# A change to a kernel

A Trainium2 kernel in raw Bass. Each change is traced through the code before it is run; then its result is given, and at the end why.

## The inputs

From the reference program:

~~~python
D_MODEL = 1024
BATCH = 1
SEQ = 512
DEPTH = 1
D_MIX = D_MODEL
D_A = D_MIX // 2
D_B = D_MIX - D_A
N_HEADS_A = 8
HEAD_DIM_A = D_A // N_HEADS_A
N_GROUPS_B = 8
GROUP_DIM_B = D_B // N_GROUPS_B
CHUNK = 128
CONV_WIDTH = 31
D_IN = 2 * D_A + 2 * D_B
D_FF = -(-8 * D_MODEL // (3 * 256)) * 256
N_MOD = 6
EPS = 1e-6
DEPTH_2 = 2
HEAD_DIM = 64
FOX_HEADS = 8
NSA_HEADS = 8
NSA_KV_GROUPS = 2
NSA_GROUP_SIZE = NSA_HEADS // NSA_KV_GROUPS
CMP_BLOCK = 32
CMP_STRIDE = 16
SLC_BLOCK = 64
N_SELECT = 16
WINDOW = 512
Q_BLOCK = 128
POOL_WINDOWS = (2, 4, 8, 16)
POOL_GROUP = D_MODEL // len(POOL_WINDOWS)
FFN_HIDDEN = -(-8 * D_MODEL // (3 * 256)) * 256
RMS_EPS = 1e-6
NEG_INF = -1e30
BIG = 1e30
N_EVEN = (DEPTH_2 + 1) // 2
N_ODD = DEPTH_2 // 2
MIX_WIDTH = (FOX_HEADS + NSA_HEADS) * HEAD_DIM
KV_DIM = NSA_KV_GROUPS * HEAD_DIM
IN_COLS = sum(IN_SIZES)
_drawn_inputs = setup_inputs
def setup_inputs(seed=0):
    out = dict(first_inputs(seed))
    for name, value in second_inputs(seed + 1).items():
        if name != "x":
            out[name + "_2"] = value
    return out
def setup_inputs(seed=0):
    import zlib
    import numpy as np
    out = dict(_drawn_inputs(seed))
    spreads = {}
    factors = {'b_in': 4.644, 'a_ln_g': 4.483, 'a_ln_b': 8.0, 'b_conv_b': 4.27, 'b_gn_b': 6.684}
    for name, (base, spread) in spreads.items():
        noise = np.random.default_rng([zlib.crc32(name.encode()), seed]).standard_normal(out[name].shape)
        drawn = base * np.exp(spread * noise) if base else spread * noise
        out[name] = __import__('jax').numpy.asarray(drawn.astype(out[name].dtype))
    for name, factor in factors.items():
        out[name] = (out[name] * factor).astype(out[name].dtype)
    return out
~~~

## The kernel

This version passes the check below. Parts that the changes do not touch are left out, as marked.

~~~python
from contextlib import ExitStack
import numpy as np
import concourse.bass as bass
from concourse import mybir
F32 = mybir.dt.float32
F32R = mybir.dt.float32r
ALU = mybir.AluOpType
ACT = mybir.ActivationFunctionType
P = 128
S = 512
D = 1024
C = D // P
TC = S // P
DA = D // 2
CA = DA // P
HA = 8
GB = 8
TAPS = 31
FF = 2816
CF = FF // P
KH = CF // 2
NH = 8
DH = 64
NCMP = (S // 16) - 1
# ... lines 25 to 31 stand in the diff
_SIZES = [("c", 8), ("ada_b", 64), ("norm1", 8), ("norm2", 8), ("normf", 8), ("b_in", 16), ("gn_g", 4),
          ("gn_b", 4), ("conv_b", 4), ("conv_w", 4 * 32), ("conv_1", TAPS), ("on_a", 4), ("on_b", 4), ("norm_g2", 64),
          ("pool_s", 8)]
COL = {}
_at = 0
for _n, _w in _SIZES:
    COL[_n] = _at
    _at += _w
# ... lines 40 to 48 stand in the diff
ROUND, N0, O0 = {}, {}, {}
LAG = 3
_r, _b, _o = R_P1 + 4, 16, 2 + 16
for _n in ("w_out", "ffi0", "ffo0", "att5", "att6", "att_out", "ffi1", "ffo1", "pool", "ffi2", "ffo2"):
    ROUND[_n], N0[_n], O0[_n] = _r, _b, _o
# ... lines 54 to 56 left out
def build_program(nc, xT, vec, ada_w, w_in, w_out, ffi, ffo, ln_rows, ws, bs, att_w, att_out, bf, pe, w1, w2,
                  pool_w, f2i, f2o, outT):
    ctx = ExitStack()
    with ctx:
        def sb(name, shape, dt=F32):
            return ctx.enter_context(nc.sbuf_tensor(name, shape, dt))
        def sem(name):
            return ctx.enter_context(nc.semaphore(name))
        RAW = [sb(f"raw{i}", [P, KH * P]) for i in range(4)]
        WH = [sb(f"w_hi{i}", [P, KH * P], F32R) for i in range(2)]
        WL = [sb(f"w_lo{i}", [P, KH * P], F32R) for i in range(2)]
# ... lines 68 to 71 left out
        HH = sb("h_hi", [P, C, S], F32R)
        with ExitStack() as sub:
            HS = sub.enter_context(nc.sbuf_tensor("h_scratch", [P, C, S], F32))
        HL = sb("h_lo", [P, C, S], F32R)
        TMP = sb("tmp", [P, 2, S])
# ... lines 77 to 82 left out
        CACT = sb("c_act", [P, C])
        ONE = sb("ones", [P, P])
# ... lines 85 to 91 stand in the diff
        RQ0 = DG
        PS = [ctx.enter_context(nc.psum_tensor(f"bank{i}", [P, S], F32)) for i in range(2)]
        QB = ctx.enter_context(nc.psum_tensor("bank23", [P, 2, S], F32))
        TB = ctx.enter_context(nc.psum_tensor("bank45", [P, 2, S], F32))
        PS += [QB[:, 0, :], QB[:, 1, :], TB[:, 0, :], TB[:, 1, :]]
        PS += [ctx.enter_context(nc.psum_tensor(f"bank{i}", [P, S], F32)) for i in (6, 7)]
        NS, RB, RB2 = PS[6], PS[7], PS[5]
        GL = sb("lead_gain", [P, C])
        with ExitStack() as life:
            def lb(name, shape, dt=F32):
                return life.enter_context(nc.sbuf_tensor(name, shape, dt))
            U = lb("u_act", [P, CA, S])
            V = lb("v_act", [P, CA, S])
            Y = lb("y_pad", [P, CA, S + TAPS])
            SIG = lb("sig", [P, S])
            CV = lb("conv", [P, CA, S])
# ... lines 108 to 111 left out
            YA = V
# ... lines 113 to 117 left out
            R32 = lb("r32", [P, 3, 32])
            AAC = lb("ada_acc", [P, 2, D])
# ... lines 120 to 124 left out
        with ExitStack() as life:
            def lb2(name, shape, dt=F32):
                return life.enter_context(nc.sbuf_tensor(name, shape, dt))
            with ExitStack() as sub:
                W1B = sub.enter_context(nc.sbuf_tensor("w1b", [P, 2, CMPB, DH], F32))
            AH = lb2("ao_hi", [P, C, S], F32R)
            AL = lb2("ao_lo", [P, C, S], F32R)
# ... lines 132 to 166 left out
        with ExitStack() as life:
            def lb3(name, shape, dt=F32):
                return life.enter_context(nc.sbuf_tensor(name, shape, dt))
# ... lines 170 to 172 left out
            RQ = M[:, 0, :]
            SXM, SMM = HS[:, 6, :], HS[:, 7, :]
# ... lines 175 to 192 stand in the diff
                    LT = t_
                elif name == "shift_halves":
                    SHL = t_
            LBI = t_[:, :]
# ... lines 197 to 199 left out
        whi, wlo, mm = sem("w_hi_ready"), sem("w_lo_ready"), sem("block_multiplied")
        ev = [sem(f"bank{i}_evacuated") for i in range(2)]
        raw_used = sem("raw_block_used")
        ld_ada = [sem(f"ada_block_loaded{i}") for i in range(4)]
        ada_used = sem("ada_block_added")
        ld_late = [sem(f"late_ada_loaded{i}") for i in range(2)]
        late_mul, late_used = sem("late_ada_multiplied"), sem("late_ada_added")
        ada_sum = sem("ada_vector_summed")
        ada_row, ada_flat = sem("ada_rows_summed"), sem("ada_rows_in_sbuf")
# ... lines 209 to 217 left out
        n_rb = sem("norm_broadcast")
        n_sq = sem("norm_squares")
        n_used = sem("norm_squares_summed")
        n_acc = sem("norm_running_sum")
        n_t = sem("normed_chunk")
        n_hi = sem("normed_chunk_hi")
        n_lo = sem("normed_chunk_lo")
# ... lines 225 to 237 left out
        class Norm:
            def __init__(self, count, turn, at, n_acc_):
# ... lines 240 to 246 stand in the diff
                 ("r4", C, 1, C, C, 0, 0))
        nj, at = {}, [0] * 6
        for q, (k, *counts) in enumerate(kinds):
            nj[k] = Norm(q + 1, q + 1 - (q > [n for n, *_ in kinds].index("q2")), at, counts[2])
            at = [a + b for a, b in zip(at, counts)]
        def split_hi(n, par, s, kc, rnd, first=False, count=1):
            nc.scalar.wait_ge(ld[s], 16 * (rnd + 1))
            if not first:
                nc.scalar.wait_ge(mm, n - 1)
            nc.scalar.activation(WH[par][:, 0:kc * P], RAW[s][:, 0:kc * P], ACT.Copy).then_inc(whi, count)
        def split_lo(n, par, s, kc, count=1):
            nc.vector.wait_ge(whi, n + 1)
            nc.vector.tensor_tensor(WL[par][:, 0:kc * P], RAW[s][:, 0:kc * P],
                                    WH[par][:, 0:kc * P].bitcast(F32), ALU.subtract).then_inc(wlo, count)
        def groups(eng, count, uniform, body, first=0):
# ... lines 262 to 278 left out
        def phase_splits(name, eng, step, evac, hold=False, first=0):
# ... lines 280 to 296 left out
        def block(n, par, kc, hi, lo, k0, bank, start, stop, ready=None, between=None):
            pe_ = nc.tensor
            pe_.wait_ge(wlo, n + 1)
            for k in range(kc):
                if ready is not None:
                    pe_.wait_ge(n_lo, ready + k + 1)
                w_h, w_l = WH[par][:, k * P:(k + 1) * P], WL[par][:, k * P:(k + 1) * P]
                pe_.matmul(bank[:, :], w_h, hi[:, k0 + k, :], start=start and k == 0, stop=False)
                pe_.matmul(bank[:, :], w_h, lo[:, k0 + k, :], start=False, stop=False)
                last = pe_.matmul(bank[:, :], w_l, hi[:, k0 + k, :], start=False, stop=stop and k == kc - 1)
# ... lines 307 to 313 stand in the diff
                block(n + 4 * g + t, t % 2, C, hi, lo, 0, PS[t % 2], True, True)
            def part(t, w, h_, l_, k):
                w_h, w_l = WH[w][:, k * P:(k + 1) * P], WL[w][:, k * P:(k + 1) * P]
                pe_.matmul(PS[t][:, :], w_h, h_[:, k, :], start=k == 0, stop=False)
                pe_.matmul(PS[t][:, :], w_h, l_[:, k, :], start=False, stop=False)
                return pe_.matmul(PS[t][:, :], w_l, h_[:, k, :], start=False, stop=k == C - 1)
            def shift_sums(t):
                if t == 0:
                    pe_.wait_ge(lead_sh, 2)
                for k in range(C):
                    for e, w in enumerate((WH[t], WL[t])):
                        m = pe_.matmul(PS[2][:, 2 * t:2 * t + 2], w[:, k * P:(k + 1) * P], SHL[:, k, :],
                                       start=t == 0 and k == 0 and e == 0, stop=t == 1 and k == C - 1 and e == 1,
                                       skip_group_check=True)
                return m
            for t in range(2):
                pe_.wait_ge(ev[t], cnt)
                pe_.wait_ge(wlo, n + t + 1)
                for k in range(C):
                    if t == 0:
                        pe_.wait_ge(lead_lo, k + 1)
                    part(t, t, LH, LL, k)
# ... lines 336 to 342 stand in the diff
                        pe_.wait_ge(ev[0], cnt + 1)
                        pe_.wait_ge(wlo, n + 3)
                    pe_.wait_ge(n_lo, ready + step + 1)
                    m = part(0, 0, hi, lo, step)
                    if step == C - 1:
                        m.then_inc(mm, 1)
                if step >= LAG:
                    if step == LAG:
                        pe_.wait_ge(ev[1], cnt + 1)
# ... lines 352 to 359 stand in the diff
            pe_, n = nc.tensor, N0[name]
            def part(t, k):
                w_h, w_l = WH[t][:, k * P:(k + 1) * P], WL[t][:, k * P:(k + 1) * P]
                pe_.matmul(PS[t][:, :], w_h, HH[:, k, :], start=k == 0, stop=False)
                pe_.matmul(PS[t][:, :], w_h, HL[:, k, :], start=False, stop=False)
                return pe_.matmul(PS[t][:, :], w_l, HH[:, k, :], start=False, stop=k == C - 1)
            for step in range(C + LAG):
                if step < C:
                    if step == 0:
                        pe_.wait_ge(ev[0], O0[name] // 2)
                        pe_.wait_ge(wlo, n + 1)
# ... lines 371 to 390 left out
        def pe_down(name, hid_ready, behind_first=None):
# ... lines 392 to 402 left out
            with nc.tensor.Fori(0 if behind_first is None else 1, G[name]) as g:
                for t in range(4):
                    down(g, t)
        def pe_sum(nj_):
# ... lines 407 to 412 stand in the diff
            for i in range(TC):
                nc.tensor.matmul(NS[:, i:i + 1], ACC[:, i * P:(i + 1) * P], ONE[:, 0:1], start=i == 0, stop=False,
                                 skip_group_check=True)
            nc.tensor.wait_ge(n_sq, nj_.sq + C)
# ... lines 417 to 419 left out
            m.then_inc(n_used, 1)
        def pe_bcast(nj_, bank=None):
            nc.tensor.wait_ge(n_dg, nj_.turn)
            nc.tensor.matmul((RB if bank is None else bank)[:, :], ONE[:, :], DG, start=True, stop=True).then_inc(n_rb, 1)
# ... lines 424 to 437 left out
        def dve_mean(nj_, width):
            nc.vector.wait_ge(n_used, nj_.used + 1)
            nc.vector.tensor_scalar(STAT[:, 0:4], NS[:, 0:4], 1.0 / width, EPS, ALU.mult, ALU.add).then_inc(n_ms, 1)
        def dve_diag(nj_, width, mean=True):
            if mean:
                dve_mean(nj_, width)
            diag(nj_, 4)
# ... lines 445 to 466 left out
        def pool_rsqrt(nj_):
            nc.gpsimd.wait_ge(n_ms, nj_.count)
            nc.gpsimd.tensor_tensor(STAT[:, 4:8], STAT[:, 0:4], NHALF[:, 0:4], ALU.pow).then_inc(n_rs, 1)
# ... lines 470 to 472 left out
        def sq_p1(k):
            return (U if k < CA else V)[:, k % CA, :]
        def sq_m(k):
            return M[:, k, :]
        def act_squares(nj_, K, src, ready, dst):
            for k in range(K):
                ready(k)
                nc.scalar.activation(dst(k), src(k), ACT.Square).then_inc(n_sq, 1)
        def pool_sum(nj_, K, sq):
            nc.gpsimd.wait_ge(n_sq, nj_.sq + 1)
            for k in range(1, K):
                nc.gpsimd.wait_ge(n_sq, nj_.sq + k + 1)
                if k > 1:
                    nc.gpsimd.wait_ge(n_acc, nj_.acc + k - 1)
                nc.gpsimd.tensor_tensor(ACC, sq(k), sq(0) if k == 1 else ACC, ALU.add).then_inc(n_acc, 1)
        def act_parts(nj_, K, k0=0, shift=None, behind=None):
            for k in range(K):
                nc.scalar.wait_ge(n_t, nj_.t + k + 1)
                if shift is None:
                    nc.scalar.activation(HH[:, k0 + k, :], TMP[:, k % 2, :], ACT.Copy).then_inc(n_hi, 1)
                else:
                    nc.scalar.activation(HH[:, k0 + k, :], TMP[:, k % 2, :], ACT.Identity,
                                         bias=shift(k)).then_inc(n_hi, 1)
                if behind is not None:
                    behind(k)
        def dve_parts(nj_, K, src, gain, k0=0, shift=None, bank=None, between=None, before_low=None):
            nc.vector.wait_ge(n_rb, nj_.turn)
            def low(k):
                nc.vector.wait_ge(n_hi, nj_.hi + k + 1)
                hi = HH[:, k0 + k, :].bitcast(F32)
                if shift is None:
                    nc.vector.tensor_tensor(HL[:, k0 + k, :], TMP[:, k % 2, :], hi, ALU.subtract).then_inc(n_lo, 1)
                else:
                    nc.vector.scalar_tensor_tensor(HL[:, k0 + k, :], TMP[:, k % 2, :], shift(k), hi, ALU.add,
                                                   ALU.subtract).then_inc(n_lo, 1)
            for k in range(K):
                if k >= 2:
                    nc.vector.wait_ge(n_lo, nj_.lo + k - 1)
                nc.vector.scalar_tensor_tensor(TMP[:, k % 2, :], src(k), gain(k),
                                               (RB if bank is None else bank)[:, :], ALU.mult, ALU.mult).then_inc(n_t, 1)
                if k == 1 and before_low is not None:
                    before_low()
                if k >= 1:
                    low(k - 1)
                if between is not None:
                    between(k)
            low(K - 1)
        def vcol(name, k):
            return VEC[:, COL[name] + k:COL[name] + k + 1]
        def dve_clear_acc(nj_):
            nc.vector.memset(ACC, 0.0).then_inc(n_acc, 1)
        def dve_gated(nj_, name, m, b, gate0, last=False, crossed=False):
            cnt = O0[name] // 2
            nc.vector.wait_ge(mm, m[1])
            nc.vector.scalar_tensor_tensor(X[:, bass.ds(m[0], 1), :], PS[b][:, :].rearrange("p (a s) -> p a s", a=1),
                                           MOD[:, bass.ds(gate0 + m[0], 1)], X[:, bass.ds(m[0], 1), :],
                                           ALU.mult, ALU.add).then_inc(ev[b], 1)
            if last:
                return
            nc.vector.wait_ge(n_sq, nj_.sq + m[0] + 1)
            nc.vector.wait_ge(n_acc, nj_.acc + m[0] + 1)
            nc.vector.tensor_tensor(ACC, ACC, TMP[:, b, :], ALU.add).then_inc(n_acc, 1)
            if crossed:
                dve_with_shift(m[0])
                dve_with_gain(m[0], b)
# ... lines 538 to 546 left out
        def act_gated(nj_, name, m, b, half, gain=None):
# ... lines 548 to 596 left out
        def dve_renew(r, q, js, xs, gain, use, spread=True, under_power=None, under_broadcast=None):
# ... lines 598 to 630 left out
        ff = [{k: sem(f"ffn{j}_{k}") for k in ("silu", "hid", "hid_hi", "hid_lo")} for j in range(3)]
        xs = [sem(f"x_renewed{j}") for j in range(5)]
        def act_ffi(name, s, g, t):
            j, o = 2 * g + t // 2, O0[name] // 2 + 2 * g + t // 2
            if t % 2 == 0:
                nc.scalar.wait_ge(mm, N0[name] + 4 * g + t + 1)
                nc.scalar.activation(TMP[:, t // 2, :], PS[0][:, :], ACT.Silu).then_inc(ev[0], 1)
            else:
                nc.scalar.wait_ge(ev[1], o + 1)
                nc.scalar.activation(FH[:, bass.ds(j, 1), :], TMP2[:, t // 2:t // 2 + 1, :],
                                     ACT.Copy).then_inc(s["hid_hi"], 1)
# ... lines 642 to 677 left out
        j1 = {k: sem("p1_" + k) for k in (
            "y", "yp0", "yp1", "wc", "cv", "tap", "vt", "vtc", "bn", "bna", "msv", "rsv", "ln1", "ln", "conv", "gm", "xc", "sq", "var", "v32", "sd", "rc",
            "r8t", "r8", "gb", "gx", "yb", "sp", "ya1", "ya")}
# ... lines 681 to 792 left out
        def _(pool):
            cnt = [0]
            def chain(ins):
                cnt[0] += 1
                ins.then_inc(pool_chain, 1)
                pool.wait_ge(pool_chain, cnt[0])
# ... lines 799 to 836 left out
            pool.wait_ge(ld_ws, 16)
            pool.affine_select(out=WS[:, :, :], in_=WS[:, :, :], compare_op=ALU.is_ge, fill=0.0, base=0,
# ... lines 839 to 857 stand in the diff
                if i:
                    pool.wait_ge(late_used, i)
                pool.tensor_tensor(acc, w, acc, ALU.add).then_inc(late_used, 1)
                if i + 2 < ADA_C:
                    pool.wait_ge(late_used, i + 1)
# ... lines 863 to 865 left out
            pool.wait_ge(mm, N0["att5"] + 2)
# ... lines 867 to 899 left out
            for g in range(4):
# ... lines 901 to 908 left out
                for v in range(2):
                    ins = pool.tensor_tensor(PA[:, v, g, 0:P], PA[:, v, g, 0:P], IDN[:, :], ALU.subtract)
# ... lines 911 to 916 left out
            pool_rsqrt(nj["r4"])
        @blk.tensor
        def _(pe_):
# ... lines 920 to 933 stand in the diff
                m.then_inc(ada_row, 1)
            def ada_turn(j):
                pe_.wait_ge(ada_flat, j - 1)
                for c in range(2):
                    m = pe_.matmul(PS[5][:, C * j + 4 * c:C * j + 4 * c + 4], AE[max(j - 4, 0)][:, c * P:(c + 1) * P],
                                   SEL4[:, :], start=True, stop=True)
                m.then_inc(ada_sum, 1)
            pe_.wait_ge(const_ready, 1)
            pe_sum(nj["n1"])
# ... lines 943 to 970 stand in the diff
            def conv(c):
                pe_.wait_ge(j1[f"yp{(c - 1) % 2}"], 256 * ((c - 1) // 2 + 1))
# ... lines 973 to 1031 left out
            def inside(n, k):
                if n == 12 and k == 4:
                    v_tokens()
                if n == 12 and k == 6:
                    group_turn()
# ... lines 1037 to 1048 stand in the diff
                if n in (5, 7, 9):
                    conv((n - 3) // 2)
                for e in {6: (0,), 8: (1, 2), 10: (3,)}.get(n, ()):
                    group_mean(e)
                for e in {7: (0,), 9: (1, 2), 11: (3,)}.get(n, ()):
# ... lines 1054 to 1073 stand in the diff
                if k == 0:
                    ada_turn(4)
                if k == 2:
# ... lines 1077 to 1087 stand in the diff
            def lin(name, g, t, ready=None, between=None):
                pe_.wait_ge(ev[t % 2], O0[name] // 2 + 2 * g + t // 2)
                block(N0[name] + 4 * g + t, t % 2, C, HH, HL, 0, PS[t % 2], True, True, ready, between)
            def att_part(w, low, k):
                w_h, w_l = WH[w][:, k * P:(k + 1) * P], WL[w][:, k * P:(k + 1) * P]
# ... lines 1093 to 1097 left out
            pe_.wait_ge(wlo, n5 + 1)
# ... lines 1099 to 1322 left out
            def pool_windows(g):
                pe_.wait_ge(p10["window"], g + 1)
                pe_.wait_ge(p10["zt"], TC * (g + 1))
                for mo in range(2):
                    pe_.wait_ge(ev[mo], O0["pool"] // 2 + g)
                    for i in range(TC):
                        n = P + (2 ** (g + 1) - 1 if i < TC - 1 else 0)
                        m = pe_.matmul(PS[mo][:, i * P:i * P + n], ZT[:, i, 256 * g + P * mo:256 * g + P * mo + P],
                                       PA[:, 0 if i == 0 else 1, g, 0:n], start=i == 0, stop=i == TC - 1,
                                       skip_group_check=True)
# ... lines 1333 to 1346 left out
        def _(act):
# ... lines 1348 to 1354 left out
            def group_silu(c):
                act.wait_ge(j1["gx"], c + 1)
                act.activation(CV[:, c, :], CV[:, c, :], ACT.Silu, bias=vcol("gn_b", c),
                               scale=vcol("gn_g", c)).then_inc(j1["yb"], 1)
            def shifted(c):
                act.wait_ge(j1["y"], c + 1)
                if c == 3:
                    act.wait_ge(j1["conv"], 1)
                for t in range(2, 4):
# ... lines 1364 to 1369 stand in the diff
                if n in (6, 8, 10):
                    c = (n - 4) // 2
                    act.wait_ge(j1["conv"], c)
                    act.activation(CV[:, c, :], PS[2 + (c - 1) % 2][:, :], ACT.Identity, bias=vcol("conv_b", c)).then_inc(j1["cv"], 1)
                for e in {7: (0,), 9: (1, 2), 11: (3,)}.get(n, ()):
# ... lines 1375 to 1377 left out
                    act.activation(TMP[:, e % 2, :], CV[:, CHUNKS[e], :], ACT.Square).then_inc(j1["sq"], 1)
                if n == 12:
                    act.wait_ge(j1["v32"], 1)
                    act.activation(R32[:, 1, :], R32[:, 0, :], ACT.Sqrt).then_inc(j1["sd"], 1)
                    for i in range(TC):
                        act.wait_ge(j1["vt"], i + 1)
                        act.activation(VT[:, i, :], (PS[2], PS[3], PS[4], PS[7])[i][:, :], ACT.Copy).then_inc(j1["vtc"], 1)
                    act.wait_ge(j1["r8t"], 1)
                    act.activation(R8[:, :], NS[0:GB, :], ACT.Copy).then_inc(j1["r8"], 1)
                if n == 14:
# ... lines 1388 to 1398 stand in the diff
                    split_hi(n + 2, n % 2, (n + 2) % 4, C, R_P1 + (n + 2) // 4)
                elif n == 14:
                    split_hi(n + 2, n % 2, n - 14, C, ROUND["w_out"])
                act.wait_ge(mm, n + 1)
                b, c = n % 2, n // 2
                if n < 8:
                    if n % 2 == 0:
                        act.activation(V[:, c, :], PS[0][:, :], ACT.Identity, bias=vcol("b_in", n)).then_inc(ev[0], 1)
                    else:
                        if c >= 1:
                            act.wait_ge(j1["y"], c)
                        act.activation(SIG[:, :], PS[1][:, :], ACT.Sigmoid, bias=vcol("b_in", n)).then_inc(ev[1], 1)
                elif n < 12:
                    if n == 8:
                        act.wait_ge(j1["y"], CA)
                    act.activation(V[:, n - 8, :], PS[b][:, :], ACT.Gelu, bias=vcol("b_in", n)).then_inc(ev[b], 1)
                else:
# ... lines 1416 to 1427 stand in the diff
                    split_hi(N0["w_out"] + n + 2, n % 2, (n + 2) % 4, C, ROUND["w_out"] + (n + 2) // 4)
                act_gated(nj["n2"], "w_out", n, n % 2, n // 2)
                if n == 0:
                    act.wait_ge(mod_ready, 6)
                act.activation(LH[:, n, :], X[:, n, :], ACT.Copy, scale=GS[:, 1, n:n + 1]).then_inc(lead_hi, 1)
                if n == 5:
                    ada_flatten(4)
# ... lines 1435 to 1449 stand in the diff
            act.wait_ge(lead_rq, 1)
# ... lines 1451 to 1464 stand in the diff
            def renewed(g, t):
                m, b = 2 * g + t // 2, t // 2
# ... lines 1467 to 1473 left out
            for k in range(C):
                act.wait_ge(n_t, nj["nf"].t + k + 1)
# ... lines 1476 to 1631 left out
        def _(dve):
# ... lines 1633 to 1655 left out
            dve_parts(nj["n1"], C, lambda k: X[:, k, :], lambda k: GS[:, 0, k:k + 1], shift=lambda k: MOD[:, k:k + 1],
                      between=lambda k: split_lo(1, 1, 1, C) if k == 1 else None)
# ... lines 1658 to 1673 left out
            def tap(k):
# ... lines 1675 to 1682 left out
                elif k < TAPS:
                    ins = dve.scalar_tensor_tensor(dst, Y[:, 0, k:k + S], w, dst, ALU.mult, ALU.add)
                else:
                    ins = dve.tensor_tensor(CV[:, 0, :], CV[:, 0, :], ACC, ALU.add)
# ... lines 1687 to 1706 left out
            def mixed(c):
                dve.wait_ge(j1["sp"], c + 1)
                dve.tensor_tensor(YA[:, c, :].rearrange("p (i t) -> p i t", i=TC),
                                  PS[2 + c % 2][:, :].rearrange("p (i t) -> p i t", i=TC),
                                  BS[:, c:c + 1, :].to_broadcast([P, TC, P]), ALU.add).then_inc(j1["ya1"], 1)
            def gated(c):
# ... lines 1713 to 1718 stand in the diff
                    ada_add(ada_done[0])
                    ada_done[0] += 1
            def group_mult(c):
                dve.wait_ge(j1["gb"], c + 1)
                dve.tensor_tensor(CV[:, c, :], CV[:, c, :], group_bank(c)[:, :], ALU.mult).then_inc(j1["gx"], 1)
            for n in range(16):
                for e in {7: (0,), 9: (1, 2), 11: (3,)}.get(n, ()):
                    c = CHUNKS[e]
                    dve.wait_ge(j1["gm"], e + 1)
                    dve.tensor_tensor(CV[:, c, :], CV[:, c, :], group_bank(c)[:, :], ALU.subtract).then_inc(j1["xc"], 1)
                if n == 12:
# ... lines 1730 to 1732 left out
                    dve.reciprocal(R32[:, 2, :], R32[:, 1, :]).then_inc(j1["rc"], 1)
# ... lines 1734 to 1738 left out
                if n == 14:
                    group_mult(2)
                    group_mult(3)
                    dve.wait_ge(ld_bs, 16 * 2)
                    mixed(0)
# ... lines 1744 to 1754 stand in the diff
                    split_lo(16, 0, 0, C)
                if n < 8 and n % 2:
                    c = n // 2
                    dve.wait_ge(ev[1], c + 2)
                    dve.tensor_tensor(Y[:, c, TAPS - 1:TAPS - 1 + S], V[:, c, :], SIG[:, :], ALU.mult).then_inc(j1["y"], 1)
                    if c == 0:
                        dve.wait_ge(j1["y"], 1)
                for _ in range(TAP_STEPS.get(n, 0)):
# ... lines 1763 to 1774 stand in the diff
            dve.tensor_tensor(MOD[:, 16:32], PS[5][:, 16:32], VEC[:, COL["ada_b"] + 16:COL["ada_b"] + 32], ALU.add).then_inc(mod_ready, 1)
            dve.tensor_tensor(PG[:, :], VEC[:, COL["pool_s"]:COL["pool_s"] + C],
# ... lines 1777 to 1779 left out
            def lead_low(k):
                dve.wait_ge(lead_hi, k + 1)
                dve.scalar_tensor_tensor(LL[:, k, :], X[:, k, :], GS[:, 1, k:k + 1], LH[:, k, :].bitcast(F32), ALU.mult,
                                         ALU.subtract).then_inc(lead_lo, 1)
# ... lines 1784 to 1796 stand in the diff
                              ALU.add).then_inc(mod_ready, 1)
            dve_mean(nj["n2"], D)
            last_split("w_out", dve_step)
            dve.wait_ge(lead_sh, 1)
            dve.tensor_tensor(SHL[:, :, 1], MOD[:, 32:40], SHL[:, :, 0].bitcast(F32), ALU.subtract).then_inc(lead_sh, 1)
            dve_diag(nj["n2"], D, mean=False)
            def lead_scaled(t):
# ... lines 1804 to 1810 stand in the diff
                if k == 6:
                    dve.wait_ge(mm, N0["ffi0"] + 2)
# ... lines 1813 to 1852 left out
            def renewed(g, t):
                if not t % 2:
                    return
                m, last = 2 * g + t // 2, is_last("ffo0", g, t)
# ... lines 1857 to 2136 left out
    order = [x for c in range(CA) for x in (val[c:c + 1], gate[c:c + 1])] + [v, u]
# ... lines 2138 to 2188 left out
~~~

## The check

Each version is built for the chip and then run in the instruction-level simulator with its race detector on. The run must end, and the outputs must be finite and agree with the reference within bounds. A version can fail by a data race, a semaphore race, a deadlock, NaN or inf, wrong values, a read of memory that it has not written, or a refusal by the build. The simulator fills memory that was never written with NaN and refuses most reads of bytes that still belong to an earlier tile. The race detector takes semaphore waits and drains, with what follows from them, as order. Queue order serves between TensorE's matmuls and transposes, except in the row-tile case below; on another engine it does not order a compute instruction's write after an earlier compute instruction's read, whatever the distance. It also counts as data races, when nothing orders them, two engines on one PSUM bank and 32-partition quadrant, reads included; two matmuls from different row tiles of one tiling mode into one bank and quadrant; and two Pool instructions in which different Q7 cores both read or both write the same 16 partitions, the cores being counted from each operand's start partition. A wait on an engine's compute instruction covers its earlier compute instructions. Most reads of SBUF or PSUM bytes last written under another tensor's name are refused, padding included.

## Change 1, to the kernel above

~~~diff
--- before.py
+++ after.py
@@ -25,7 +25,7 @@
 CMPB = 32
 QUADS = 8
 TAP_STEPS = {n: 6 if n < 4 else 5 for n in range(2, 8)}
-ADA_STEPS = [2, 2, 1, 1, 1, 1, 1, 1, 2, 2, 2, 2, 2, 0, 0, 0] + [2, 2, 2, 2, 2, 1, 1, 0]
+ADA_STEPS = [2, 2, 1, 1, 1, 1, 1, 1, 2, 2, 2, 2, 0, 0, 0, 0] + [1, 2, 2, 1, 0, 0, 0, 0]
 CHUNKS = (1, 0, 2, 3)
 EPS = 1e-6
 NEG = -1e30
@@ -40,9 +40,9 @@
 NVEC = _at
 ADA_N = 8
 ADA_A = 2 * C
-ADA_B = (ADA_N - 4) * C
-ADA_C = 2 * C
-PER = ADA_B // 16
+ADA_L = 3
+ADA_B = (ADA_N - 2 - ADA_L) * C
+ADA_C = ADA_L * C
 R_P1 = ADA_A // 4
 G = {"w_out": 2, "ffi0": 11, "ffo0": 4, "att5": 2, "att6": 4, "att_out": 2, "ffi1": 11, "ffo1": 4,
      "pool": 1, "ffi2": 11, "ffo2": 4}
@@ -85,7 +85,7 @@
         STAT = sb("stat", [P, 16])
         NHALF = sb("nhalf", [P, 4])
         SEL4 = sb("row_group", [P, 4])
-        AE = [RAW[3][:, D:D + 2 * P], RAW[2][:, D:D + 2 * P]] + [HS[:, 0, 2 * P * i:2 * P * i + 2 * P] for i in range(2)]
+        AE = [RAW[3][:, D:D + 2 * P]] + [HS[:, i // 2, 2 * P * (i % 2):2 * P * (i % 2) + 2 * P] for i in range(ADA_L)]
         ACC = TMP2[:, 0, :]
         DG = TMP2[:, 1, :]
         LX, LA, LE = TMP[0:NH, 0, :], TMP[0:NH, 1, :], TMP2[0:NH, 0, :]
@@ -175,18 +175,26 @@
             TXM, TMM = HS[:, 2:4, :], HS[:, 4:6, :]
             LW, LACC = (M[:, 4 * i:4 * i + 4, :].rearrange("p (r a) s -> p r (a s)", r=2) for i in range(2))
         with ExitStack() as life:
+            life.enter_context(nc.sbuf_tensor("late_gap", [P, 20, S], F32))
+            LATE = [life.enter_context(nc.sbuf_tensor("late_acc", [P, D], F32))[:, :], LACC[:, 0, :], LACC[:, 1, :]]
+        with ExitStack() as life:
             life.enter_context(nc.sbuf_tensor("final_lead_gap", [P, 2 * CF, S], F32))
             FLL = life.enter_context(nc.sbuf_tensor("final_lead_lo", [P, C, S], F32R))
             FSH = life.enter_context(nc.sbuf_tensor("final_shift_halves", [P, C, 2], F32R))
             FBI = life.enter_context(nc.sbuf_tensor("final_lead_bias", [P, 1], F32))
         with ExitStack() as life:
-            for name, shape, dt in (("lead_gap0", [P, 14, S], F32), ("lead_hi_t", [P, C, S], F32R),
-                                    ("lead_gap1", [P, 10, S], F32), ("lead_lo_t", [P, C, S], F32R),
+            for name, shape, dt in (("lead_gap0", [P, 8, S], F32), ("conv_hi", [P, CA, S], F32R),
+                                    ("lead_gap1", [P, 2, S], F32), ("lead_hi_t", [P, C, S], F32R),
+                                    ("conv_lo", [P, CA, S], F32R), ("lead_gap2", [P, 6, S], F32), ("lead_lo_t", [P, C, S], F32R),
                                     ("lead_tmp", [P, 2, S], F32), ("shift_halves", [P, C, 2], F32R),
                                     ("lead_bias_t", [P, 2], F32)):
                 t_ = life.enter_context(nc.sbuf_tensor(name, shape, dt))
                 if name == "lead_hi_t":
                     LH = t_
+                elif name == "conv_hi":
+                    NBH = t_
+                elif name == "conv_lo":
+                    NBL = t_
                 elif name == "lead_lo_t":
                     LL = t_
                 elif name == "lead_tmp":
@@ -240,7 +248,7 @@
                 self.count, self.turn = count, turn
                 self.sq, self.used, self.acc, self.t, self.hi, self.lo = at
                 self.acc_end = at[2] + n_acc_
-        kinds = (("n1", C, 1, C - 1, C, C, C), ("nb", CA, 1, CA - 1, CA, CA, CA), ("na", CA, 1, CA - 1, CA, CA, CA),
+        kinds = (("n1", C, 1, C - 1, C, C, C), ("nb", CA, 1, 1, CA, CA, CA), ("na", CA, 1, 2, CA, CA, CA),
                  ("n2", C, 1, C, C, C, C), ("nf", C, 1, C, C, 0, 0), ("q0", 0, 1, 0, 0, C, C),
                  ("r1", C, 1, C, C, 0, 0), ("q1", 0, 1, 0, 0, C, C), ("r2", C, 1, C, C, 0, 0),
                  ("q2", 0, 1, 0, 0, 0, 0), ("r3", C, 1, C, C, 0, 0), ("q3", 0, 1, 0, 0, C, C),
@@ -307,7 +315,7 @@
                 if between is not None and k < kc - 1:
                     between(k)
             last.then_inc(mm, 1)
-        def pe_phase_led(name, hi, lo, ready, inside_lead, behind_lead, behind_first):
+        def pe_phase_led(name, hi, lo, ready, inside_lead, midway):
             pe_, n, cnt = nc.tensor, N0[name], O0[name] // 2
             def up(g, t):
                 nc.tensor.wait_ge(ev[t % 2], cnt + 2 * g + t // 2)
@@ -336,7 +344,6 @@
                     if t == 0:
                         inside_lead(k)
                 shift_sums(t).then_inc(mm, 1)
-            behind_lead()
             for step in range(C + LAG):
                 if step < C:
                     if step == 0:
@@ -352,8 +359,11 @@
                         pe_.wait_ge(wlo, n + 4)
                     m = part(1, 1, hi, lo, step - LAG)
             m.then_inc(mm, 1)
-            behind_first()
-            with nc.tensor.Fori(1, G[name]) as g:
+            with nc.tensor.Fori(1, G[name] // 2 + 1) as g:
+                for t in range(4):
+                    up(g, t)
+            midway()
+            with nc.tensor.Fori(G[name] // 2 + 1, G[name]) as g:
                 for t in range(4):
                     up(g, t)
         def pe_phase_renewed(name, q):
@@ -407,6 +417,16 @@
             nc.tensor.wait_ge(n_acc, nj_.acc_end)
             for i in range(TC):
                 m = nc.tensor.matmul(NS[:, i:i + 1], ACC[:, i * P:(i + 1) * P], ONE[:, 0:1], start=True, stop=True)
+            m.then_inc(n_used, 1)
+        def pe_sum_parts(nj_, squares, count):
+            nc.tensor.wait_ge(n_acc, nj_.acc_end)
+            nc.tensor.wait_ge(n_sq, nj_.sq + count)
+            parts = [ACC] + squares
+            for e, part in enumerate(parts):
+                for i in range(TC):
+                    m = nc.tensor.matmul(NS[:, i:i + 1], part[:, i * P:(i + 1) * P], ONE[:, 0:1],
+                                         start=e == 0 and i == 0, stop=e == len(parts) - 1 and i == TC - 1,
+                                         skip_group_check=True)
             m.then_inc(n_used, 1)
         def pe_sum_last(nj_):
             nc.tensor.wait_ge(n_acc, nj_.acc_end)
@@ -839,19 +859,22 @@
                                pattern=[[0, HA], [1, P]], channel_multiplier=-1).then_inc(const_ready, 1)
             pool.wait_ge(j1["msv"], 1)
             pool.tensor_tensor(STAT[:, 12:16], STAT[:, 8:12], NHALF[:, :], ALU.pow).then_inc(j1["rsv"], 1)
-            for q, sq in (("nb", lambda k: Y[:, k, 0:S]), ("na", sq_p1)):
-                pool_sum(nj[q], CA, sq)
-                pool_rsqrt(nj[q])
+            pool_sum(nj["nb"], 2, lambda k: Y[:, k, 0:S])
+            pool_rsqrt(nj["nb"])
+            pool_sum(nj["na"], 3, sq_p1)
+            pool_rsqrt(nj["na"])
             pool_rsqrt(nj["n2"])
-            pool.wait_ge(ada_row, 4)
+            pool.wait_ge(ada_row, 3)
+            pool.wait_ge(mm, N0["ffi0"] + 2)
             pool.wait_ge(n_lo, nj["n2"].lo + C)
+            chain(pool.memset(LATE[0], 0.0))
             chain(pool.memset(LACC, 0.0))
             def late_load(i, src):
                 pool.dma_start(LW[:, i % 2, :], src).then_inc(ld_late[i % 2], 16)
             for i in range(2):
                 late_load(i, ada_w[ADA_A + ADA_B + i])
             for i in range(ADA_C):
-                w, acc = LW[:, i % 2, :], LACC[:, i // C, :]
+                w, acc = LW[:, i % 2, :], LATE[i // C]
                 pool.wait_ge(ld_late[i % 2], 16 * (i // 2 + 1))
                 pool.tensor_scalar(w, w, CACT[:, i % C:i % C + 1], None, ALU.mult).then_inc(late_mul, 1)
                 pool.wait_ge(late_mul, i + 1)
@@ -920,14 +943,14 @@
             def ada_sums(j, bank, sem_, count):
                 pe_.wait_ge(sem_, count)
                 for k in range(C):
-                    acc = (AAC[:, j % 2, :] if j < ADA_N - 2 else LACC[:, j - ADA_N + 2, :])[:, k * P:(k + 1) * P]
+                    acc = AAC[:, j % 2, :][:, k * P:(k + 1) * P]
                     m = pe_.matmul(bank[:, C * j + k:C * j + k + 1], acc, ONE[:, 0:1],
                                    start=True, stop=True)
                 m.then_inc(ada_sum, 1)
             def ada_rows(j, sem_, count):
                 pe_.wait_ge(sem_, count)
-                acc = AAC[:, j % 2, :] if j < ADA_N - 2 else LACC[:, j - ADA_N + 2, :]
-                bank = PS[4] if j == ADA_N - 1 else PS[5]
+                acc = AAC[:, j % 2, :] if j < ADA_N - ADA_L else LATE[j - ADA_N + ADA_L]
+                bank = PS[{ADA_N - 3: 3, ADA_N - 1: 4}.get(j, 5)]
                 for g in range(4):
                     m = pe_.matmul(bank[32 * g:32 * g + 32, P:3 * P].rearrange("p (c m) -> p c m", c=2), ONE[:, 0:32],
                                    acc.rearrange("p (c g m) -> p g c m", c=2, g=4)[:, g], start=True, stop=True)
@@ -943,28 +966,38 @@
             ada_sums(0, PS[5], raw_used, C)
             pe_bcast(nj["n1"])
             ada_sums(1, PS[5], raw_used, 2 * C)
-            def first_two(n, bank_count, order, ready, at=None):
-                def part(t, k, e):
-                    w_h, w_l = WH[t][:, k * P:(k + 1) * P], WL[t][:, k * P:(k + 1) * P]
-                    pe_.matmul(PS[t][:, :], w_h, HH[:, k, :], start=e == 0, stop=False)
-                    pe_.matmul(PS[t][:, :], w_h, HL[:, k, :], start=False, stop=False)
-                    return pe_.matmul(PS[t][:, :], w_l, HH[:, k, :], start=False, stop=e == C - 1)
+            def part(t, k, hi, lo, first, last):
+                w_h, w_l = WH[t][:, k * P:(k + 1) * P], WL[t][:, k * P:(k + 1) * P]
+                pe_.matmul(PS[t][:, :], w_h, hi, start=first, stop=False)
+                pe_.matmul(PS[t][:, :], w_h, lo, start=False, stop=False)
+                return pe_.matmul(PS[t][:, :], w_l, hi, start=False, stop=last)
+            def first_two():
                 for step in range(C + LAG):
                     if step >= LAG:
                         if step == LAG:
-                            pe_.wait_ge(ev[1], bank_count)
-                            pe_.wait_ge(wlo, n + 2)
-                        m = part(1, order[step - LAG], step - LAG)
-                    if at is not None:
-                        at(step)
+                            pe_.wait_ge(ev[1], 1)
+                            pe_.wait_ge(wlo, 2)
+                        k = step - LAG
+                        m = part(1, k, HH[:, k, :], HL[:, k, :], k == 0, k == C - 1)
                     if step < C:
                         if step == 0:
-                            pe_.wait_ge(ev[0], bank_count)
-                            pe_.wait_ge(wlo, n + 1)
-                        pe_.wait_ge(n_lo, ready + step + 1)
-                        m0 = part(0, order[step], step)
+                            pe_.wait_ge(ev[0], 1)
+                            pe_.wait_ge(wlo, 1)
+                        pe_.wait_ge(n_lo, nj["n1"].lo + step + 1)
+                        m0 = part(0, step, HH[:, step, :], HL[:, step, :], step == 0, step == C - 1)
                         if step == C - 1:
                             m0.then_inc(mm, 1)
+                m.then_inc(mm, 1)
+            def out_chunk(k):
+                return (HH[:, k, :], HL[:, k, :]) if k < CA else (NBH[:, k - CA, :], NBL[:, k - CA, :])
+            def out_part(t, k):
+                hi, lo = out_chunk(k)
+                return part(t, k, hi, lo, k == CA, k == CA - 1)
+            def out_block(n):
+                pe_.wait_ge(ev[n % 2], O0["w_out"] // 2 + n // 2)
+                pe_.wait_ge(wlo, N0["w_out"] + n + 1)
+                for k in (4, 5, 6, 7, 0, 1, 2, 3):
+                    m = out_part(n % 2, k)
                 m.then_inc(mm, 1)
             def group_bank(c):
                 return PS[4] if c in (0, 3) else PS[7]
@@ -1037,12 +1070,12 @@
                 if n == 14 and k in (2, 6):
                     spatial(k // 4 * 2)
                     spatial(k // 4 * 2 + 1)
+                if n == 14 and k == 5:
+                    pe_sum_parts(nj["nb"], [Y[:, 2, 0:S], Y[:, 3, 0:S]], CA)
                 if n == 15 and k == 0:
-                    pe_sum(nj["nb"])
-                if n == 15 and k == 6:
                     pe_.wait_ge(j1["gx"], CA)
                     pe_bcast(nj["nb"], PS[4])
-            first_two(0, 1, range(C), nj["n1"].lo)
+            first_two()
             for n in range(2, 16):
                 pe_.wait_ge(ev[n % 2], n // 2 + 1)
                 block(n, n % 2, C, HH, HL, 0, PS[n % 2], True, True, None, lambda k: inside(n, k))
@@ -1054,20 +1087,38 @@
                     group_var(e)
                 if n in (7, 13):
                     ada_rows(2 + n // 13, ada_used, C * (1 + n // 13))
-                if n in (9, 15):
-                    ada_turn(2 + n // 15)
+                if n == 9:
+                    ada_turn(2)
                 if n in (12, 13):
                     group_scale(2 * (n - 12))
                     group_scale(2 * (n - 12) + 1)
-            def other_half(step):
-                if step == 3:
-                    pe_sum(nj["na"])
-                if step == 4:
-                    pe_bcast(nj["na"])
-            first_two(N0["w_out"], O0["w_out"] // 2, (4, 5, 6, 7, 0, 1, 2, 3), nj["nb"].lo, other_half)
+            n_out = N0["w_out"]
+            pe_.wait_ge(ev[0], O0["w_out"] // 2)
+            pe_.wait_ge(wlo, n_out + 1)
+            for k in range(CA, C - 1):
+                pe_.wait_ge(n_lo, nj["nb"].lo + k - CA + 1)
+                out_part(0, k)
+            pe_sum_parts(nj["na"], [sq_p1(3)], CA)
+            pe_.wait_ge(ev[1], O0["w_out"] // 2)
+            pe_.wait_ge(wlo, n_out + 2)
+            for k in range(CA, C - 1):
+                out_part(1, k)
+            pe_.wait_ge(n_lo, nj["nb"].lo + CA)
+            out_part(0, C - 1)
+            pe_bcast(nj["na"])
+            out_part(1, C - 1)
+            ada_turn(3)
+            for step in range(CA + 2):
+                if step < CA:
+                    pe_.wait_ge(n_lo, nj["na"].lo + step + 1)
+                    m = out_part(0, step)
+                    if step == CA - 1:
+                        m.then_inc(mm, 1)
+                if step >= 2:
+                    m = out_part(1, step - 2)
+            m.then_inc(mm, 1)
             for n in range(2, C):
-                pe_.wait_ge(ev[n % 2], O0["w_out"] // 2 + n // 2)
-                block(N0["w_out"] + n, n % 2, C, HH, HL, 0, PS[n % 2], True, True)
+                out_block(n)
                 if n == 4:
                     ada_rows(4, ada_used, C * 3)
             def inside_lead(k):
@@ -1077,11 +1128,12 @@
                     pe_sum_last(nj["n2"])
                 if k == 6:
                     pe_bcast(nj["n2"])
-            pe_phase_led("ffi0", HH, HL, nj["n2"].lo, inside_lead, lambda: ada_rows(5, ada_used, C * 4),
-                         lambda: ada_turn(5))
-            ada_rows(6, late_used, C)
-            ada_rows(7, late_used, 2 * C)
+            pe_phase_led("ffi0", HH, HL, nj["n2"].lo, inside_lead, lambda: ada_rows(5, late_used, C))
+            ada_rows(6, late_used, 2 * C)
+            ada_rows(7, late_used, 3 * C)
             def last_turns():
+                pe_.wait_ge(ada_flat, ADA_N - 2)
+                ada_turn(5)
                 ada_turn(6)
                 ada_turn(7)
             pe_down("ffo0", ff[0]["hid_lo"], last_turns)
@@ -1364,6 +1416,12 @@
                     for g in range(4):
                         act.dma_start(YP[32 * t:32 * t + 32, (c - 1) % 2, g, :],
                                       Y[32 * g:32 * g + 32, c, t:t + S + 4 * (QUADS - 1)]).then_inc(j1[f"yp{(c - 1) % 2}"], 16)
+            def conv_hi(k):
+                act.wait_ge(n_t, nj["nb"].t + k + 1)
+                act.activation(NBH[:, k, :], CV[:, k, :], ACT.Copy).then_inc(n_hi, 1)
+            def gated_square(k):
+                act.wait_ge(j1["ya"], k + 1)
+                act.activation(sq_p1(k), YA[:, k, :], ACT.Square).then_inc(n_sq, 1)
             def before_block(n):
                 if n in (4, 6, 8):
                     shifted(n // 2 - 1)
@@ -1388,11 +1446,17 @@
                     for c in range(CA):
                         group_silu(c)
                     act_squares(nj["nb"], CA, lambda k: CV[:, k, :], lambda k: act.wait_ge(j1["yb"], k + 1), lambda k: Y[:, k, 0:S])
+                    act.activation(R32[:, 0, 0:1], ONE[:, 0:1], ACT.Gelu)
+                    gated_square(0)
+                    gated_square(1)
                 if n == 15:
-                    act_squares(nj["na"], 3, lambda k: YA[:, k, :], lambda k: act.wait_ge(j1["ya"], k + 1), sq_p1)
+                    conv_hi(0)
+                    conv_hi(1)
+                    gated_square(2)
+                    conv_hi(2)
             def ada_flatten(j):
                 act.wait_ge(ada_row, j - 1)
-                act.activation(AE[max(j - 4, 0)], (PS[4] if j == ADA_N - 1 else PS[5])[:, P:3 * P], ACT.Copy).then_inc(ada_flat, 1)
+                act.activation(AE[max(j - 4, 0)], PS[{ADA_N - 3: 3, ADA_N - 1: 4}.get(j, 5)][:, P:3 * P], ACT.Copy).then_inc(ada_flat, 1)
             for n in range(16):
                 before_block(n)
                 if n < 14:
@@ -1416,12 +1480,9 @@
                     act.activation(U[:, n - 12, :], PS[b][:, :], ACT.Gelu, bias=vcol("b_in", n)).then_inc(ev[b], 1)
                 if n in (8, 14):
                     ada_flatten(2 + n // 14)
-            def last_square(k):
-                if k == 1:
-                    act.wait_ge(j1["ya"], CA)
-                    act.activation(sq_p1(3), YA[:, 3, :], ACT.Square).then_inc(n_sq, 1)
-                    split_hi(17, 1, 1, C, ROUND["w_out"])
-            act_parts(nj["nb"], CA, k0=CA, behind=last_square)
+            split_hi(17, 1, 1, C, ROUND["w_out"])
+            gated_square(3)
+            conv_hi(3)
             act_parts(nj["na"], CA)
             for n in range(C):
                 if n < C - 1:
@@ -1435,15 +1496,13 @@
             last_split("w_out", act_step)
             act.wait_ge(mod_ready, 7)
             act.activation(SHL[:, :, 0], MOD[:, 32:40], ACT.Copy).then_inc(lead_sh, 1)
-            split_hi(N0["ffi0"] + 2, 0, 2, C, ROUND["ffi0"])
             def beside_chunk(k):
                 if k == 0:
+                    split_hi(N0["ffi0"] + 2, 0, 2, C, ROUND["ffi0"])
                     act.activation(LT[:, 0, :], PS[0][:, :], ACT.Copy).then_inc(ev[0], 1)
                 if k == 4:
                     act.wait_ge(mm, N0["ffi0"] + 2)
                     act.activation(LT[:, 1, :], PS[1][:, :], ACT.Copy).then_inc(ev[1], 1)
-                if k == 5:
-                    ada_flatten(5)
                 if k == 3:
                     split_hi(N0["ffi0"] + 3, 1, 3, C, ROUND["ffi0"])
             act_parts(nj["n2"], C, shift=lambda k: MOD[:, 32 + k:33 + k], behind=beside_chunk)
@@ -1451,14 +1510,15 @@
             act.wait_ge(lead_bias, 1)
             act.activation(LT[:, 0, :], LT[:, 0, :], ACT.Silu, bias=LBI[:, 0:1]).then_inc(lead_silu, 1)
             split_hi(N0["ffi0"] + 4, 0, 0, C, ROUND["ffi0"] + 1)
+            act_ffi("ffi0", ff[0], 0, 2)
             act.wait_ge(lead_hid, 1)
             act.activation(FH[:, 0, :], TMP2[:, 0, :], ACT.Copy).then_inc(ff[0]["hid_hi"], 1)
-            act_ffi("ffi0", ff[0], 0, 2)
             split_hi(N0["ffi0"] + 5, 1, 1, C, ROUND["ffi0"] + 1)
             act_ffi("ffi0", ff[0], 0, 3)
             phase_splits("ffi0", act, act_step, lambda g, t: act_ffi("ffi0", ff[0], g, t), first=1)
-            ada_flatten(6)
-            ada_flatten(7)
+            act.wait_ge(ada_row, ADA_N - 2)
+            for j in range(ADA_N - ADA_L, ADA_N):
+                ada_flatten(j)
             act.wait_ge(coef, 1)
             act.activation(FSH[:, :, 0], GS[:, 0, :], ACT.Copy).then_inc(f_sh, 1)
             act.wait_ge(mod_ready, 10)
@@ -1713,6 +1773,12 @@
                 dve.wait_ge(j1["ya1"], c + 1)
                 dve.wait_ge(ev[c % 2], 8 + c // 2)
                 dve.tensor_tensor(YA[:, c, :], YA[:, c, :], U[:, c, :], ALU.mult).then_inc(j1["ya"], 1)
+            def conv_normed(k):
+                dve.scalar_tensor_tensor(CV[:, k, :], CV[:, k, :], vcol("on_b", k), PS[4][:, :], ALU.mult,
+                                         ALU.mult).then_inc(n_t, 1)
+            def conv_low(k):
+                dve.wait_ge(n_hi, nj["nb"].hi + k + 1)
+                dve.tensor_tensor(NBL[:, k, :], CV[:, k, :], NBH[:, k, :].bitcast(F32), ALU.subtract).then_inc(n_lo, 1)
             taps_done, ada_done = [0], [0]
             def ada_step(n):
                 for _ in range(ADA_STEPS[n]):
@@ -1744,11 +1810,17 @@
                     mixed(1)
                     gated(0)
                     gated(1)
+                    dve_diag(nj["nb"], DA)
                     mixed(2)
                     mixed(3)
+                    dve.wait_ge(n_rb, nj["nb"].turn)
+                    conv_normed(0)
+                    conv_normed(1)
                 if n == 15:
-                    dve_diag(nj["nb"], DA)
+                    conv_low(0)
+                    conv_normed(2)
                     gated(2)
+                    conv_low(1)
                 if n < 14:
                     split_lo(n + 2, n % 2, (n + 2) % 4, C)
                 elif n == 14:
@@ -1763,12 +1835,13 @@
                     tap(taps_done[0])
                     taps_done[0] += 1
                 ada_step(n)
-            def beside(k):
-                if k == 2:
-                    split_lo(17, 1, 1, C)
-            dve_parts(nj["nb"], CA, lambda k: CV[:, k, :], lambda k: vcol("on_b", k), k0=CA, bank=PS[4], between=beside,
-                      before_low=lambda: gated(3))
-            dve_diag(nj["na"], DA)
+            gated(3)
+            conv_normed(3)
+            conv_low(2)
+            dve_mean(nj["na"], DA)
+            split_lo(17, 1, 1, C)
+            conv_low(3)
+            dve_diag(nj["na"], DA, mean=False)
             dve_parts(nj["na"], CA, lambda k: YA[:, k, :], lambda k: vcol("on_a", k))
             dve_clear_acc(nj["n2"])
             dve.wait_ge(ada_sum, 4)
@@ -1784,13 +1857,17 @@
             for n in range(C):
                 if n < C - 1:
                     split_lo(N0["w_out"] + n + 2, n % 2, (n + 2) % 4, C)
-                for k in {C - 3: (0,), C - 2: (1, 2), C - 1: (3, 4, 5, 6)}.get(n, ()):
+                dve_gated(nj["n2"], "w_out", (n, N0["w_out"] + n + 1), n % 2, 16, last=True)
+                for k in {4: (0, 1), 5: (2, 3), 6: (4, 5)}.get(n, ()):
                     if k == 0:
                         dve.wait_ge(mod_ready, 6)
                     lead_low(k)
-                dve_gated(nj["n2"], "w_out", (n, N0["w_out"] + n + 1), n % 2, 16, last=n == C - 1)
                 if n < C - 1:
                     ada_step(16 + n)
+                    dve.wait_ge(n_sq, nj["n2"].sq + n + 1)
+                    dve.wait_ge(n_acc, nj["n2"].acc + n + 1)
+                    dve.tensor_tensor(ACC, ACC, TMP[:, n % 2, :], ALU.add).then_inc(n_acc, 1)
+            lead_low(C - 2)
             lead_low(C - 1)
             dve.wait_ge(ada_sum, 5)
             dve.tensor_tensor(MOD[:, 32:40], PS[5][:, 32:40], VEC[:, COL["ada_b"] + 32:COL["ada_b"] + 40],
@@ -1804,7 +1881,7 @@
                 dve.wait_ge(ev[t], O0["ffi0"] // 2 + 1)
                 dve.tensor_tensor(LT[:, t, :], LT[:, t, :], RB[:, :], ALU.mult).then_inc(lead_rq, 1)
             def beside_chunk(k):
-                if k == 0:
+                if k == 2:
                     split_lo(N0["ffi0"] + 2, 0, 2, C)
                 if k == 4:
                     split_lo(N0["ffi0"] + 3, 1, 3, C)
~~~

### Trace

1. The hunks, in order.
- `ADA_STEPS` is shortened. `ADA_L = 3`, so `ADA_B` and `ADA_C` both become 24; `PER` is removed.
- `AE` has one RAW[3] slice and three h_scratch slices.
- `LATE` is added. Its first entry is `late_acc`, at rows 20-22 of the life region (a row is 512 fp32).
- `conv_hi` (rows 8-12) and `conv_lo` (rows 22-26) are placed in the old gaps.
- `kinds`: n_acc counts become nb 1 and na 2.
- `pe_phase_led` loses two callbacks and gains `midway`. `pe_sum_parts` is added.
- Pool: shorter sums, plus a `mm` wait and a `LATE[0]` memset.
- PE: `ada_rows` bank map, `out_part`/`out_block`, a new w_out opening, and `last_turns`.
- ACT: `conv_hi`, `gated_square`, a Gelu on R32, and moved splits and flattens.
- DVE: `conv_normed`/`conv_low`, reordered w_out steps, and `split_lo` moved from chunk 0 to 2.

2. Counts. The first 16 `ADA_STEPS` give 4+6+8 = 18 and the last eight give 6, total 24 = ADA_B. Late loads use indices 40..63, and 16+24+24 = 64. `ada_rows(3)` waits 16, reached at DVE n=10. `ada_rows(4)` waits 24, reached at w_out n=3, and PE asks after block 4. No cycle.

3. Does `conv_hi` overwrite live data? U is rows 0-4, V is 4-8, and Y starts at 8, taking 4·543 elements. NBH therefore lies over Y. `conv_hi(0)` waits n_t, and DVE incremented that after `n_rb`. PE's broadcast needs n_dg, hence n_used from `pe_sum_parts`, which waits n_acc (Pool has read Y0 and Y1) and itself reads Y2 and Y3. Every printed reader of those squares precedes the write. NBH stops at row 12, short of CV and LH.

4. Does `conv_lo` hit AAC, VT or WS? The allocation lines of VT and WS are left out. VT and WS are last needed by the spatial matmuls at n=14, k=6, before the n=15 broadcast that DVE waits for. AAC is live longer and its address is not printed; nothing shown puts it in rows 22-26.

5. Opening counters. nb: Pool makes one ACC add and PE adds Y2 and Y3. na: two adds, and PE adds U3. Each sum covers four squares. In `pe_sum_parts` only the first matmul has start: the PSUM page of the Trainium skill says this clears bits over the bank, not data, so later first-touch columns overwrite and the following parts accumulate. NS is reused for na only after the nb broadcast waited n_dg, behind DVE's read. Pool rewrites ACC for na only after `pool_rsqrt(nb)`, so PE's nb read is over.

6. Deadlock around n=14. ACT's `gated_square(1)` waits ya 2. DVE `gated(1)` needs ev[1] ≥ 8, given by n=13, and sp 2, from PE k=2. PE k=5 needs four nb squares, which ACT issues earlier. DVE `dve_diag` follows; PE k=6 spatial work needs only mixed results DVE has already made. DVE then waits n_rb from PE n=15 k=0; block 15 needs wlo 16, made at DVE n=13, and ev[1] 8. It proceeds.

7. n=15. DVE `conv_low(0)` waits ACT `conv_hi(0)`. `gated(2)` needs ev[0] ≥ 9, given by ACT's n=14 evacuation. ACT `gated_square(2)` then passes, then `conv_hi(2)`. After the loop `gated(3)` needs ev[1] 9, from n=15, and PE block 15 asks for nothing further.

8. w_out opening. PE takes chunks 4-6 of block 0 after n_lo 3, then the na sum. DVE meanwhile does `conv_low(2)`, then `dve_mean`, waiting for that sum; ACT supplies the fourth square before `conv_hi(3)`. DVE next makes split 17, `conv_low(3)` and the diagonal. PE wants them in that same order. Start is at k=4 and stop at k=3 for both banks. mm increments after step 3 and step 5, one each. na writes HH[0:4] only after ACT waited mm 16, so block 15 has read it.

9. In-place operands. `conv_normed` rewrites CV after PE consumed n_sq+4, so ACT's reads are over. `conv_low` reads CV behind n_hi, which follows n_t. U squares wait for ya, so `gated` has read U. The Gelu rewrites R32[:,0,0:1], which ACT's Sqrt read. ACT has meanwhile waited gx from DVE, behind the reciprocal after sd; same-engine order is not relied on.

10. w_out loop. DVE n=6 `lead_low(5)` needs lead_hi 6, from ACT n=5, whose TMP slot needs at most earlier ACC adds. The delayed ACC add therefore closes no printed cycle, and n=7 still skips it. LH over CV is written after mod_ready 6, behind DVE's last CV read.

11. ffi0 lead. ACT's split +2 now follows HH chunk 0. DVE `low(0)` needs only that chunk. `low(1)` waits for ACT past mm +1, which needs only the lead of bank 0, whose k=6 broadcast already occurred. DVE's `split_lo` at k=2 then finds whi set. `act_ffi(0,2)` writes TMP[1] after mm +3, which required n_lo 8, so `low(7)` has read it. The hid_hi order stays chunk 0, then 1.

12. `late_acc` lies on LH's last two rows. Pool waits `N0["ffi0"] + 2`, so both lead blocks have read LH, and lead_lo preceded them. Could FH rows cover it? If FH starts the region, its chunks 20 and 21 are written at g=10; PE reads `LATE[0]` after g=5, and the hidden write follows a later matmul. The base of FH is left out. Once the waits ahead of Pool's late loads are met, late_used 8 depends on DMA and Pool only.

13. Banks of the late rows: j=5 → PS[3], j=6 → PS[5], j=7 → PS[4], all distinct. ACT waits ada_row 6 (rows 2..7). PE waits ada_flat 6 before turn 5 writes PS[5], so no flatten is reading that bank. AE[1..3] lie on HL rows 0 and 1, filled after all ffi0 reads. ACT then waits mod_ready 10. DVE's hidden code must wait for the turns before it; its exact line, in particular where `ada_sum` is awaited, is left out. An early wait there would hang, but none is printed.

14. `PER` has no printed use. The lead layout still totals 40 rows up to LT, and LH, LL and LT keep their offsets.

15. No fault follows from printed lines. The riskiest new access is NBH over Y's squares, closed by the n_sq/n_acc → n_used → n_rb → n_t chain. What remains open is hidden: AAC's address, FH's base and the ada_sum wait. The forecast is a pass.

Verdict before the run: it passes the check (chance of passing: 76 in 100).

### Result

The version passed the check. It also gave the right result on a Trainium2 chip.

## Why change 1 passed

A near version failed with a data race:

~~~text
PsumBankConflict: PSUM bank conflict (core 0): PE WRITE(bank45) and the earlier Activation READ(bank45) both use PSUM bank 5, partitions 0-31, and nothing orders them: the earlier instruction is Activation instruction #237 and engine PE is only synchronized with Activation instructions through #236.
Prior Instruction I-6141 : ACT Activation wait:S[ada_rows_summed]>=5 out=[dt.float32@h_scratch_set+256:[[4096, 128], [1, 256]]] in=[dt.float32@bank45_set+640:[[1024, 128], [1, 256]], 0, 1, 0] func=ActivationFunctionType.Copy  update:S[ada_rows_in_sbuf]++1
[cut]
~~~

From that version to this one:

~~~diff
--- before.py
+++ after.py
@@ -1133,4 +1133,5 @@
             ada_rows(7, late_used, 3 * C)
             def last_turns():
+                pe_.wait_ge(ada_flat, ADA_N - 2)
                 ada_turn(5)
                 ada_turn(6)
~~~

The tightest place is PSUM bank 5 in the late adaLN rows. `ada_rows(6, ...)` puts its rows in `PS[5]`, and `ada_flatten(6)` reads `PS[5][:, P:3 * P]` on ScalarE. `ada_turn(5)` then writes columns 40 to 47 of the same bank from TensorE.

By itself `ada_turn(5)` waits only for `ada_flat` 4, which covers flattens 2 to 5. The added line `pe_.wait_ge(ada_flat, ADA_N - 2)` raises that to 6, so flattens 6 and 7 are over as well.

The near version lacked exactly this line. Its message names ACT instruction #237 with `wait:S[ada_rows_summed]>=5`, reading `bank45` at +640 (512 + 128) and writing `h_scratch` at +256. That is `ada_flatten(6)` into `AE[2]`. TensorE was synchronized only through #236, likely `ada_flatten(5)`. The PE writer is not printed by id; it is likely a matmul of `ada_turn(5)`.

The columns are disjoint, but the PSUM page's rule goes by bank and quadrant: two engines there at once collide on the chip too. The near version on a chip: not run.

The trace in hindsight. The forecast was right. Step 13 decided it: it placed rows 5, 6 and 7 in banks 3, 5 and 4, counted the six rows 2 to 7 that ScalarE waits for, and closed the access with the wait for `ada_flat` 6 before turn 5. The pass settles, for the simulator's run, the doubts left on hidden lines: AAC's address in step 4, FH's base in step 12, and the place of the `ada_sum` wait in step 13, which did not hang. Steps 4, 12 and 13 rested partly on those left-out lines.

To carry over. When late results are batched so that one engine fills a PSUM bank while another still has copies out of that bank pending, check that the wait before the fill counts every such copy, even at disjoint columns, and not only the copy that feeds it.
